# A change to a kernel

A Trainium2 kernel in raw Bass. Each change is traced through the code before it is run; then its result is given, and at the end why.

## The inputs

From the reference program:

~~~python
D_MODEL = 1024
BATCH = 1
SEQ = 1024
DEPTH = 1
DEC_BATCH = 8
DEC_SEQ = 1
PAST_LEN = 2048
PAGE_SIZE = 128
N_HEADS = 8
KV_HEADS = 2
HEADS_PER_GROUP = N_HEADS // KV_HEADS
HEAD_DIM = 64
Q_DIM = N_HEADS * HEAD_DIM
KV_DIM = KV_HEADS * HEAD_DIM
CMP_LEN = 32
CMP_STRIDE = 16
CMP_HID = 2 * HEAD_DIM
SEL_LEN = 64
N_SEL_BLOCKS = 16
WINDOW = 512
Q_BLOCK = 128
GM_GROUPS = 4
GM_CHUNK = 128
GM_DIM = D_MODEL // 2
GM_GROUP_DIM = GM_DIM // GM_GROUPS
D_FF = -(-8 * D_MODEL // (3 * 256)) * 256
PLE_DIM = 256
N_BUCKETS = 32
MAX_DISTANCE = 128
EPS = 1e-6
NEG_INF = -1e30
FORCE_SCORE = 1e6
IN_DIM = Q_DIM + 6 * KV_DIM + 3 * N_HEADS + 2 * GM_DIM + 2 * D_MODEL
kernel_name = 'nsa_gmlp_parallel_hybrid_step'
~~~

The reference program's inputs, by name, type and shape:

~~~text
x_prompt: float32 [1, 1024, 1024]
x_sample: float32 [8, 1, 1024]
cache_cmp_kv: float32 [1, 160, 128, 2, 2, 64]
cache_slc_kv: float32 [1, 160, 128, 2, 2, 64]
state_win_kv: float32 [1, 8, 512, 2, 2, 64]
page_table: int32 [8, 16]
p_prompt: float32 [1, 1, 1024, 256]
p_sample: float32 [1, 8, 1, 256]
rel_bias: float32 [32, 8]
ln_mix_pre: float32 [1, 1024]
w_in: float32 [1, 1024, 4376]
cmp_pe_k: float32 [1, 32, 64]
cmp_w1_k: float32 [1, 2048, 128]
cmp_w2_k: float32 [1, 128, 64]
cmp_pe_v: float32 [1, 32, 64]
cmp_w1_v: float32 [1, 2048, 128]
cmp_w2_v: float32 [1, 128, 64]
gm_ln_g: float32 [1, 512]
gm_ln_b: float32 [1, 512]
gm_ws: float32 [1, 4, 128, 128]
gm_bs: float32 [1, 4, 128]
w_branch_nsa: float32 [1, 512, 1024]
w_branch_gm: float32 [1, 512, 1024]
w_out: float32 [1, 1024, 1024]
ln_mix_post: float32 [1, 1024]
ln_ffn_pre: float32 [1, 1024]
w_ffn_gate: float32 [1, 1024, 2816]
w_ffn_up: float32 [1, 1024, 2816]
w_ffn_down: float32 [1, 2816, 1024]
ln_ffn_post: float32 [1, 1024]
w_ple: float32 [1, 256, 1024]
w_ple_gate: float32 [1, 1024, 1024]
ln_ple_post: float32 [1, 1024]
~~~

## The kernel

This version passes the check below. Parts that the changes do not touch are left out, as marked.

~~~python
from contextlib import ExitStack
import concourse.bass as bass
from concourse import mybir
F32 = mybir.dt.float32
F32R = mybir.dt.float32r
I32 = mybir.dt.int32
ALU = mybir.AluOpType
ACT = mybir.ActivationFunctionType
AX = mybir.AxisListType.X
P = 128
D = 1024
T = 1024
B = 8
N = T + B
NT = 3
NW = N // NT
DC = D // P
TT = T // P
FFN_PARTS = (6, 6, 5, 5)
FP = max(FFN_PARTS)
# ... lines 21 to 25 left out
NSEL = 33
# ... lines 27 to 35 left out
def tokens(ap):
    return ap.rearrange("p (n w) -> p n w", n=NT)
def chunks(ap, n):
    return ap.rearrange("p (c t) -> p c t", c=n)
class Core:
    pass
class Stage:
    def __init__(self, k, name):
        self.k, self.name, self.stack, self.mine = k, name, ExitStack(), []
# ... lines 45 to 47 left out
    def sems(self, names):
        new = [self.k.nc.alloc_semaphore(f"{self.name}_{n}") for n in names.split()]
        self.mine += new
        return new
# ... lines 52 to 58 left out
def build(nc, g, out, scratch, kept):
    with ExitStack() as ctx:
# ... lines 61 to 65 left out
        sizes = {"X": DC * N, "H": DC * N, "Z": 21360, "W": 2048, "CW": 4096}
        sb("slab", [P, sum(sizes.values()) + 8])
# ... lines 68 to 73 left out
        k.X = place("X", "X", [P, DC, N])
        k.HL = place("HL", "X", [P, DC, N], F32R)
# ... lines 76 to 80 left out
        k.XL = place("XL", "Z", [P, DC, N], F32R)
        k.W = place("W", "W", [P, 2, DC, P])
        k.CW = place("CW", "CW", [P, 4096])
        k.WS = place("WS", "CW", [P, 2, 2, DC, P], F32R)
        k.E = sb("E", [P, 5632])
        k.R1 = sb("R1", [P, N])
        k.ident = sb("ident", [P, P])
        k.ones = sb("ones", [P, P])
        k.gains = sb("gains", [P, 5, DC])
        k.gtok = sb("gtok", [P, TT, 24])
        k.gfm = sb("gfm", [24, B])
        k.pid = sb("pid", [P, B], I32)
        k.relb = sb("relb", [33, H])
        k.tiny = sb("tiny", [P, 16])
        k.kvtok = k.Z[:, 0:9 * KV].rearrange("p (t f) -> p t f", f=KV)
        o = 9 * KV
        k.Q = chunks(k.Z[:, o:o + 4 * N], 4)
        k.KT3 = chunks(k.Z[:, o + 3 * N:o + 6 * N], 3)
        o += 4 * N
        k.KT = chunks(k.Z[:, o:o + 2 * N], 2)
        o += 2 * N
        k.OG = chunks(k.Z[:, o:o + 4 * N], 4)
        o += 4 * N
        k.ON = chunks(k.Z[:, o:o + 4 * N], 4)
        k.ONr = k.Z[:, o:o + 4 * N]
        k.MT = chunks(k.Z[:, 0:8 * N], 8)
# ... lines 107 to 112 stand in the diff
        k.KC = k.E[:, 0:9 * P].rearrange("p (b n) -> p b n", b=9)
        k.VC = k.E[:, 9 * P:18 * P].rearrange("p (b n) -> p b n", b=9)
        k.QS8 = k.Hr[:, 8192:8256].rearrange("p (b h) -> p b h", b=B)
        k.OC = k.E[:, 5176:5240].rearrange("p (b h) -> p b h", b=B)
        k.BB = k.ON[:, 0:2, 0:704]
        k.S = samples(k.ONr[:, 2 * N:2 * N + 704])
        k.unit = k.ONr[:, 704:832]
        k.GT = k.ONr[:, 832:960]
        k.cmp_past = [k.ONr[:, 0:4096], k.Hr[:, 0:4096]]
        k.w1 = k.CW[:].rearrange("p (kv c m) -> p kv c m", kv=2, c=16)
        k.cmp_gathered = [ctx.enter_context(nc.semaphore(f"cmp_gathered_{i}")) for i in range(2)]
        k.w1_in = ctx.enter_context(nc.semaphore("w1_in"))
        k.kv_stored = ctx.enter_context(nc.semaphore("kv_stored"))
        xr = k.X[:].rearrange("p c t -> p (c t)")
        k.past = [x[:, 4096 * i:4096 * (i + 1)] for x in (xr, k.Hr) for i in range(2)]
        k.gathered = [ctx.enter_context(nc.semaphore(f"gathered_{i}")) for i in range(4)]
        k.NB = k.E[:, 2304:4352].rearrange("p (h j) -> p h j", h=H)
        k.BC = k.E[:, 4352:5304].rearrange("p (h m) -> p h m", h=H)
        k.WM = k.E[:, 5304:5432]
        k.used = []
        load_x(k)
        norm_stage(k, "norm1", k.X, spill=True)
        project_kv(k)
        project_quv(k)
        spatial_gate(k)
        compress(k)
        forget_semaphores(k)
        select_blocks(k)
        sample_attention(k)
        bias_tables(k)
        prompt_attention(k)
# ... lines 144 to 155 stand in the diff
    with Stage(k, "load") as st:
        xtok = k.Z[:, 0:9 * D].rearrange("p (t f) -> p t f", f=D)
        ps = st.psum("ps", [P, 4, 1024])
        x_in = st.sems(" ".join(f"x_in_{t}" for t in range(9)))
        eye_in, const_in, ones_set, transposed, copied, rel_in, rel_sub, pid_in, pid_mul = st.sems(
            "eye_in const_in ones_set transposed copied rel_in rel_sub pid_in pid_mul")
        pid1 = st.stack.enter_context(nc.sbuf_tensor("pid1", [P, B + 1], I32))
        far = st.stack.enter_context(nc.sbuf_tensor("far", [32, H], F32))
        block = st.block()
        @block.sync
        def _(sp):
            sp.dma_start(k.ident[:], g["eye"]).then_inc(eye_in, 16)
            for t in range(TT):
                sp.dma_start(xtok[:, t, :], g["x_prompt"][t * P:(t + 1) * P, :]).then_inc(x_in[t], 16)
            sp.dma_start(xtok[0:B, TT, :], g["x_sample"]).then_inc(x_in[TT], 16)
            for i, n in enumerate(("ln_mix_pre", "ln_mix_post", "ln_ffn_pre", "ln_ffn_post", "ln_ple_post")):
                sp.dma_start(k.gains[:, i, :], g[n].rearrange("a (c p) -> p (a c)", p=P),
                             allow_slow_non_contiguous=True).then_inc(const_in, 16)
            sp.wait_ge(const_in, 5 * 16)
        @block.scalar
        def _(act):
            act.dma_start(k.relb[0:32, :], g["rel_bias"]).then_inc(rel_in, 16)
            act.dma_start(far[:], g["rel_bias"][31:32, :].to_broadcast([32, H])).then_inc(rel_in, 16)
            for i in range(16):
                act.dma_start(pid1[8 * i:8 * i + 8, 0:B],
                              g["page_table"][:, i:i + 1].rearrange("b i -> i b").to_broadcast([8, B]),
# ... lines 182 to 184 left out
        def _(pool):
# ... lines 186 to 188 left out
            nc.gpsimd.tensor_tensor(k.pid[:], pid1[:, 0:B], pid1[:, B:B + 1].to_broadcast([P, B]),
                                    ALU.add).then_inc(pid_mul, 1)
            pool.wait_ge(pid_mul, 2)
        @block.tensor
        def _(pe):
            pe.wait_ge(eye_in, 16)
            for t in range(9):
                m = P if t < TT else B
                pe.wait_ge(x_in[t], 16)
                if t >= 4:
                    pe.wait_ge(copied, t - 3)
                for c in range(DC):
                    last = nc.tensor.transpose(ps[:, t % 4, c * P:c * P + m], xtok[0:m, t, c * P:(c + 1) * P],
                                               k.ident[0:m, 0:m])
                last.then_inc(transposed, 1)
        @block.vector
        def _(dve):
            nc.vector.memset(k.ones[:], 1.0 / D).then_inc(ones_set, 1)
            nc.vector.memset(k.relb[32:33, :], NEG).then_inc(ones_set, 1)
            for t in range(9):
                m = P if t < TT else B
                dve.wait_ge(transposed, t + 1)
                nc.vector.tensor_copy(k.X[:, :, t * P:t * P + m],
                                      ps[:, t % 4].rearrange("p (c t) -> p c t", c=DC)[:, :, 0:m]).then_inc(copied, 1)
            dve.wait_ge(rel_in, 32)
            nc.vector.tensor_tensor(k.relb[0:32, :], k.relb[0:32, :], far[:], ALU.subtract).then_inc(rel_sub, 1)
            dve.wait_ge(rel_sub, 1)
            dve.wait_ge(ones_set, 2)
            dve.wait_ge(copied, 9)
def forget_semaphores(k):
# ... lines 219 to 232 stand in the diff
        def adds_before(c, pool):
            return sum((x in on_pool) == pool for x in range(c + 1))
        block = st.block()
        @block.sync
        def _(sp):
            if spill:
                sp.dma_start(k.kept, k.X[:].rearrange("p c t -> p (c t)")).then_inc(spilled, 16)
# ... lines 240 to 246 stand in the diff
            act.wait_ge(inverse, 2)
# ... lines 248 to 260 stand in the diff
                else:
                    dve.wait_ge(summed, c)
                    nc.vector.tensor_tensor(ssq, ssq, sq[:, c % 2, :], ALU.add).then_inc(summed, 1)
            dve.wait_ge(mean, 1)
            nc.vector.tensor_scalar(tokens(rstd), ps[:, :, 0:NW], EPS, None, ALU.add).then_inc(inverse, 1)
            dve.wait_ge(inverse, 1)
            nc.vector.reciprocal(rstd, rstd).then_inc(inverse, 1)
            dve.wait_ge(root, 1)
            if residual is None:
                return
            gain = k.gains[:, residual, :]
            def add(c):
                dve.wait_ge(scaled, c + 1)
                nc.vector.tensor_tensor(k.X[:, c, :], onto[:, c, :], ring[:, c % 4, :], ALU.add).then_inc(added, 1)
            for c in range(DC):
                if c >= 4:
                    if c - 4 in on_pool:
                        dve.wait_ge(added_pool, adds_before(c - 4, True))
                    else:
                        dve.wait_ge(added, adds_before(c - 4, False))
                nc.vector.scalar_tensor_tensor(out=ring[:, c % 4, :], in0=src[:, c, :], scalar=gain[:, c:c + 1],
                                               in1=rstd, op0=ALU.mult, op1=ALU.mult).then_inc(scaled, 1)
                if c and c - 1 not in on_pool:
                    add(c - 1)
            add(DC - 1)
            dve.wait_ge(added, DC - len(on_pool))
        @block.gpsimd
        def _(pool):
            if residual is not None:
                for n, c in enumerate(on_pool):
                    pool.wait_ge(scaled, c + 1)
                    nc.gpsimd.tensor_tensor(k.X[:, c, :], onto[:, c, :], ring[:, c % 4, :], ALU.add).then_inc(added_pool, 1)
                pool.wait_ge(added_pool, len(on_pool))
class NormSplit:
    def __init__(self, k, st, gain, rstd):
        self.k, self.gain, self.rstd = k, gain, rstd
        self.scaled, self.hi_done, self.lo_done = st.sems("h_scaled h_hi h_lo")
        self.ring = chunks(k.E[:, 2 * N:5 * N], 3)
    def vector(self, dve):
        k, nc = self.k, self.k.nc
        def scale(c):
            if c >= 3:
                dve.wait_ge(self.lo_done, c - 2)
            nc.vector.scalar_tensor_tensor(out=self.ring[:, c % 3, :], in0=k.X[:, c, :], scalar=k.gains[:, self.gain, c:c + 1],
# ... lines 305 to 319 left out
def gemm_tile(k, acc, s, src, nk):
    for c in range(nk):
        for n in range(NT):
            last = k.nc.tensor.matmul(acc[:, s, n, 0:NW], k.W[:, s, c, :], src[:, c, n * NW:(n + 1) * NW],
                                      start=(c == 0), stop=(c == nk - 1))
    return last
def split_tile(k, acc, s, ws, hi, lo, nk, first=0, more=False, wait=None):
    for c in range(first, nk):
        if wait is not None:
            wait[0].wait_ge(wait[1], c + 1)
        for part, src in ((0, hi), (0, lo), (1, hi)):
            for n in range(NT):
                last = k.nc.tensor.matmul(acc[:, s, n, 0:NW], k.WS[:, ws, part, c, :], src[:, c, n * NW:(n + 1) * NW],
                                          start=(c == 0 and part == 0 and src is hi), stop=(c == nk - 1 and part == 1 and not more))
# ... lines 334 to 340 left out
def project_kv(k):
    nc, g, out, w = k.nc, k.g, k.out, k.g["w_in"]
    with Stage(k, "kv") as st:
        acc = st.psum("acc", [P, 2, NT, 512])
        tp = st.psum("tp", [P, 2, 512])
        mm_done, acc_free, evacuated, tr_done, tp_free, samples_copied, hi_done, split_done, slot_ok = st.sems(
            "mm_done acc_free evacuated tr_done tp_free samples_copied hi_done split_done slot_ok")
        tmp = chunks(k.E[:, 0:2 * N], 2)
# ... lines 349 to 382 left out
        def _(pe):
            pe.sem_inc(mm_done, 2)
            pe.sem_inc(tr_done, 6)
            with pe.Fori(0, 3) as i:
                for s in range(2):
                    pe.wait_ge(split_done, 2 * i + s + 3)
                    pe.wait_ge(acc_free, 2 * i + s + 1)
# ... lines 390 to 394 left out
            pe.wait_ge(acc_free, 7)
# ... lines 396 to 411 left out
        def _(act):
            act.sem_inc(acc_free, 2)
            h.scalar(act)
            with act.Fori(0, 3) as i:
                for s in range(2):
                    act.wait_ge(mm_done, 2 * i + s + 3)
                    act.wait_ge(tr_done, 6 * i + 3 * s + 3)
                    nc.scalar.activation(tokens(tmp[:, s, :]), acc[:, s, :, 0:NW], ACT.Copy).then_inc(evacuated, 1)
                    if s == 0:
                        nc.scalar.activation(tokens(k.KT3[:, i, :]), acc[:, s, :, 0:NW], ACT.Copy).then_inc(acc_free, 1)
                    else:
                        act.wait_ge(evacuated, 2 * i + s + 1)
                        act.sem_inc(acc_free, 1)
            act.wait_ge(mm_done, 9)
            act.wait_ge(tr_done, 6 + 15)
            nc.scalar.activation(tokens(tmp[0:24, 0, :]), acc[0:24, 0, :, 0:NW], ACT.Sigmoid).then_inc(evacuated, 1)
# ... lines 428 to 449 left out
def project_quv(k):
    nc, w = k.nc, k.g["w_in"]
    with Stage(k, "quv") as st:
        acc = st.psum("acc", [P, 2, NT, 512])
        tp = st.psum("tp", [P, 2, 512])
        mm_done, acc_free, tr_done, tp_free, hi_done, split_done, slot_ok = st.sems(
            "mm_done acc_free tr_done tp_free hi_done split_done slot_ok")
        tmp = chunks(k.ONr[:, 0:2 * N], 2)
# ... lines 458 to 476 left out
        def _(pe):
            pe.sem_inc(mm_done, 2)
            pe.sem_inc(tr_done, 6)
            with pe.Fori(0, 2) as i:
                for s in range(2):
                    pe.wait_ge(split_done, 2 * i + s + 3)
                    pe.wait_ge(acc_free, 2 * i + s + 1)
                    split_tile(k, acc, s, s, k.HH, k.HL, DC).then_inc(mm_done, 1)
            with pe.Fori(0, 2) as i:
                for s in range(2):
                    pe.wait_ge(split_done, 2 * i + s + 7)
                    pe.wait_ge(acc_free, 2 * i + s + 5)
                    split_tile(k, acc, s, s, k.HH, k.HL, DC).then_inc(mm_done, 1)
            with pe.Fori(0, 2) as i:
                for s in range(2):
                    pe.wait_ge(split_done, 2 * i + s + 11)
                    pe.wait_ge(acc_free, 2 * i + s + 9)
                    split_tile(k, acc, s, s, k.HH, k.HL, DC).then_inc(mm_done, 1)
                for s in range(2):
                    pe.wait_ge(acc_free, 2 * i + s + 2 + 8 + 1)
# ... lines 497 to 517 left out
        def _(act):
            act.sem_inc(acc_free, 2)
            with act.Fori(0, 2) as i:
                for s in range(2):
                    act.wait_ge(mm_done, 2 * i + s + 3)
                    nc.scalar.activation(tokens(k.Q[:, 2 * i + s, :]), acc[:, s, :, 0:NW], ACT.Copy,
                                         scale=HD ** -0.5).then_inc(acc_free, 1)
            with act.Fori(0, 2) as i:
                for s in range(2):
                    act.wait_ge(mm_done, 2 * i + s + 7)
                    nc.scalar.activation(tokens(k.OG[:, 2 * i + s, :]), acc[:, s, :, 0:NW],
                                         ACT.Gelu_apprx_tanh).then_inc(acc_free, 1)
            with act.Fori(0, 2) as i:
                for s in range(2):
                    act.wait_ge(mm_done, 2 * i + s + 11)
                    act.wait_ge(tr_done, 6 * i + 3 * s + 3)
                    nc.scalar.activation(tokens(tmp[:, s, :]), acc[:, s, :, 0:NW],
                                         ACT.Gelu_apprx_tanh).then_inc(acc_free, 1)
# ... lines 536 to 549 left out
def spatial_gate(k):
    nc, g, out = k.nc, k.g, k.out
    NG = 4
    with Stage(k, "gm") as st:
# ... lines 554 to 556 left out
        const_in, w_turned, w_masked, stats, norm, v_ready, mixed, biased, mixed_free, smp_t, smp, stores = st.sems(
# ... lines 558 to 612 left out
        def _(dve):
# ... lines 614 to 623 left out
            nc.vector.tensor_scalar(rs, mv[:, :, 1], EPS, None, ALU.add).then_inc(norm, 1)
# ... lines 625 to 640 left out
            for a, b, m in ((0, TT, P), (TT, 9, B)):
                v = k.vtok[0:m, a:b, :]
                last = nc.vector.tensor_tensor(v, v, bb[0:m, :].unsqueeze(1).to_broadcast([m, b - a, GM]), ALU.add)
                last.then_inc(stats if a == 0 else v_ready, 1)
            dve.wait_ge(stats, 31)
            for q in range(NG):
                dve.wait_ge(mixed, q + 1)
                nc.vector.tensor_tensor(mix[:, q % 2, :].rearrange("p (c t) -> p c t", c=TT),
                                        ps[:, q % 2].rearrange("p (c t) -> p c t", c=TT),
                                        bs[:, q, :].unsqueeze(1).to_broadcast([P, TT, P]), ALU.add).then_inc(mixed_free, 1)
# ... lines 651 to 653 left out
            for q in range(NG):
                nc.vector.tensor_scalar(vs[:, q, :], sp_[:, q * B:(q + 1) * B], w00[:, q:q + 1], bs[:, q, 0:1],
                                        ALU.mult, ALU.add).then_inc(smp, 1)
# ... lines 657 to 663 left out
def compress(k):
    nc, g = k.nc, k.g
    with Stage(k, "cmp") as st:
# ... lines 667 to 670 left out
        prompt_in, regrouped_k, regrouped_v, w_in, w2_cleared, w2_placed, pe_done, pe_copied, tr_done, tp_copied, pre_done, silu_done, kv_done, kv_copied = st.sems(
            "prompt_in regrouped_k regrouped_v w_in w2_cleared w2_placed pe_done pe_copied tr_done tp_copied pre_done silu_done kv_done kv_copied")
        G = [x.rearrange("p (r f) -> p r f", r=16) for x in k.cmp_past]
        RG = [k.W[:].rearrange("p a c m -> p (a c m)")[:, 0:2048], k.E[:, 3584:5632]]
        TR = k.Hr[:, 4096:8192].rearrange("p (kv c g n) -> p kv c g n", kv=2, c=8, g=2)
        w1 = k.w1
        sh = k.E[:, 2304:2816].rearrange("p (kv g n) -> p kv g n", kv=2, g=2)
        w2k = k.E[:, 2816:3072].rearrange("p (g m) -> p g m", g=2)
        w2v = k.E[:, 3072:3136]
        pos = k.E[:, 3136:3168].rearrange("p (kv c) -> p kv c", kv=2)
# ... lines 681 to 808 left out
def select_blocks(k):
    nc, g = k.nc, k.g
    R = B * H
    with Stage(k, "sel") as st:
        ps = st.psum("ps", [P, 8, 512])
        cleared, q_placed, const_in, scored, negated, exped, inverted, scaled, turned, turned_out, imp1, imp1_out, imp, imp_out, placed, out_c, ranked, row, widened, mask_turned, mask_out, bias_out, tables, cleared_self, oc_out, lg, qf = st.sems(
            "cleared q_placed const_in scored negated exped inverted scaled turned turned_out imp1 imp1_out imp imp_out placed "
# ... lines 816 to 832 left out
        SC = room(36, R)[:, 0:NSEL]
        before = room(NSEL * NSEL, R)
# ... lines 835 to 843 left out
        sq = "p (j i) -> p j i"
# ... lines 845 to 890 left out
        def _(dve):
            nc.vector.memset(QS, 0.0).then_inc(cleared, 1)
            nc.vector.memset(k.QS8, 0.0).then_inc(cleared, 1)
            nc.vector.tensor_copy(relb64.rearrange("p (b h) -> p b h", b=B), k.relb[:].unsqueeze(1).to_broadcast([33, B, H])).then_inc(lg, 1)
            dve.wait_ge(cleared, 2)
# ... lines 896 to 912 left out
            for i in range(2):
# ... lines 914 to 916 left out
                for x in (16, 21):
                    nc.vector.tensor_tensor(bb[0:B, :, x, :], own[:, 32 * i:32 * i + 32].rearrange("p (b h) -> p b h", h=H),
                                            ps[0:B, 2, 160:168].unsqueeze(1).to_broadcast([B, 4, H]), ALU.add).then_inc(tables, 1)
# ... lines 920 to 938 left out
            one = SC.unsqueeze(1).to_broadcast([R, NSEL, NSEL])
            other = SC.unsqueeze(2).to_broadcast([R, NSEL, NSEL])
            nc.vector.tensor_tensor(C1.rearrange(sq, j=NSEL), one, other, ALU.is_gt).then_inc(ranked, 1)
            nc.vector.tensor_tensor(C2.rearrange(sq, j=NSEL), one, other, ALU.is_equal).then_inc(ranked, 1)
# ... lines 943 to 945 left out
            nc.vector.tensor_tensor(C1, C1, C2, ALU.add).then_inc(ranked, 1)
            dve.wait_ge(ranked, 4)
            nc.vector.tensor_reduce(cnt, C1.rearrange(sq, j=NSEL), AX, ALU.add).then_inc(ranked, 1)
# ... lines 949 to 958 left out
            for i in range(2):
                nc.vector.tensor_tensor(samples(k.BB[:, i, :])[:, :, 0:16, :],
                                        ps[:, 2, 0:128].rearrange("p (r h) -> p r h", h=H).unsqueeze(1).to_broadcast([P, 4, 16, H]),
                                        MASK[:, 32 * i:32 * i + 32].rearrange("p (b h) -> p b h", h=H).unsqueeze(2)
                                        .to_broadcast([P, 4, 16, H]), ALU.add).then_inc(tables, 1)
# ... lines 964 to 972 left out
def sample_attention(k):
    nc, g = k.nc, k.g
    with Stage(k, "smp") as st:
# ... lines 976 to 979 left out
        win_in = st.sems(" ".join(f"win_in_{j}" for j in range(4)))
        tr_done, copied_even, copied_odd, scored, added, maxed, max_turned, max_out, diag, max_spread, centred, exped, summed, sum_spread, inverted, factor, p_ready, pv_done, o_cleared, o_copied, o_turned, o_done, turn_now = st.sems(
            "tr_done copied_even copied_odd scored added maxed max_turned max_out diag max_spread centred exped summed sum_spread "
            "inverted factor p_ready pv_done o_cleared o_copied o_turned o_done turn_now")
        copied = (copied_even, copied_odd)
        G = [x.rearrange("p (r f) -> p r f", r=16) for x in k.past]
        GW = k.CW[:].rearrange("p (j r f) -> p j r f", j=4, r=4)
        kT = k.E[:, 2304:2304 + 2048].rearrange("p (u n) -> p u n", u=4)
# ... lines 988 to 990 left out
        M1, dg, L1, F = (k.ONr[:, o + 64 * i:o + 64 * (i + 1)] for i in range(4))
# ... lines 992 to 1023 left out
        def _(pe):
            with pe.Fori(0, 2) as i:
                for u in range(20):
# ... lines 1027 to 1033 left out
                    for x in range(4):
                        src = G[j][:, 4 * q + x, 0:P] if q < 4 else GW[:, j, x, 0:P]
                        last = nc.tensor.transpose(tp[:, u % 4, x * P:(x + 1) * P], src, k.ident[:])
# ... lines 1037 to 1048 left out
                pe.wait_ge(summed, 2 * i + 2)
# ... lines 1050 to 1074 left out
        def _(dve):
# ... lines 1076 to 1078 left out
            with dve.Fori(0, 2) as i:
                def add(pair):
                    dve.wait_ge(scored, 4 * i + 2 * pair + 2)
                    x = k.S[:, 2 * pair:2 * pair + 2]
                    y = sc[:, pair, 0:352].rearrange("p (b c h) -> p b c h", b=2, h=H)
                    z = k.BB[:, bass.ds(i, 1), pair * 352:(pair + 1) * 352].rearrange("p a (b c h) -> p (a b) c h", b=2, h=H)
                    for c0, c1, m in ((0, 16, P), (17, 21, P), (16, 17, B), (21, 22, B)):
                        nc.vector.tensor_tensor(x[0:m, :, c0:c1, :], y[0:m, :, c0:c1, :], z[0:m, :, c0:c1, :], ALU.add).then_inc(added, 1)
                for u in range(1, 20, 2):
                    dve.wait_ge(tr_done, 20 * i + u + 1)
                    nc.vector.tensor_copy(kT[:, u % 4, :], tp[:, u % 4, :]).then_inc(copied_odd, 1)
                    if u == 13:
                        add(0)
                add(1)
# ... lines 1093 to 1105 left out
                for r, (c0, c1) in enumerate(parts):
                    nc.vector.tensor_reduce(L1.rearrange(by_branch, r=2, b=4)[:, r], pb[:, :, c0:c1, :].rearrange("p b c h -> p b h c"),
                                            AX, ALU.add).then_inc(summed, 1)
                dve.wait_ge(sum_spread, i + 1)
                nc.vector.reciprocal(F, misc[:, 64:128]).then_inc(inverted, 1)
                dve.wait_ge(inverted, i + 1)
                gates = k.GT.rearrange("p (r x) -> p r x", r=2)[:, :, bass.ds(32 * i, 32)]
                nc.vector.tensor_tensor(F.rearrange("p (r x) -> p r x", r=2), F.rearrange("p (r x) -> p r x", r=2), gates,
                                        ALU.mult).then_inc(factor, 1)
                dve.wait_ge(factor, i + 1)
                for r, (c0, c1) in enumerate(parts):
                    f = F[:, 32 * r:32 * r + 32].rearrange("p (b h) -> p b h", b=4).unsqueeze(2).to_broadcast([P, 4, c1 - c0, H])
# ... lines 1118 to 1123 left out
                for gr in range(2):
                    h0 = slice(gr * HD, (gr + 1) * HD)
                    nc.vector.tensor_tensor(k.ON[h0, :, bass.ds(4 * i + T, 4)],
                                            misc[h0, P:2 * P].rearrange("p (b h) -> p h b", b=4)[:, 4 * gr:4 * gr + 4, :],
                                            k.OC[h0, bass.ds(4 * i, 4), 4 * gr:4 * gr + 4].rearrange("p b h -> p h b"),
                                            ALU.add).then_inc(o_done, 1)
            dve.wait_ge(o_done, 4)
def bias_tables(k):
    nc, g = k.nc, k.g
    with Stage(k, "bias") as st:
        ps = st.psum("ps", [P, 4, 512])
        pc = st.psum("pc", [P, 512])
        const_in, repeated, row_done, row_out, shifted, turned_in, cmp_done, cmp_set, cmp_out, gates = st.sems(
# ... lines 1137 to 1182 left out
def prompt_attention(k):
    nc = k.nc
    with Stage(k, "att") as st:
# ... lines 1186 to 1189 left out
        q_ready, scored_s, scored_w, exp_s, exp_w, exp_c, biased, negated, factor, p_ready, pt_done, pt_copied, pv_done, o_copied, turn_cmp = st.sems(
# ... lines 1191 to 1204 left out
        x_back, = st.sems("x_back")
        block = st.block()
        @block.sync
        def _(sp):
            sp.dma_start(k.X[:].rearrange("p c t -> p (c t)"), k.kept).then_inc(x_back, 16)
# ... lines 1210 to 1271 left out
        def _(act):
            def exps(tile, c, gr):
# ... lines 1274 to 1276 left out
                for j, (done, src, dst) in enumerate((
# ... lines 1278 to 1281 left out
                    nc.scalar.activation(dst, src, ACT.Exp, bias=nm[gr][:, j:j + 1],
# ... lines 1283 to 1319 left out
        def _(dve):
# ... lines 1321 to 1326 left out
            def biases_and_maxima(tile, c, gr):
# ... lines 1328 to 1331 left out
                ab = (2 * c + gr) * adds + sum(8 * (3 + (x >= 4)) for x in range(t))
# ... lines 1333 to 1336 left out
                nc.vector.tensor_tensor(x, x, nb, ALU.add).then_inc(biased, 1)
# ... lines 1338 to 1342 left out
                nc.vector.tensor_tensor(x, x, nb, ALU.add).then_inc(biased, 1)
                if len(wb) == 5:
                    nc.vector.tensor_tensor(sW[:, 0:P], sW[:, 0:P], k.WM, ALU.add).then_inc(biased, 1)
                x = sW[:, CMP:CMP + NCP]
                a = 56 - 8 * t
                nc.vector.tensor_tensor(x, x, k.BC[:, hd, a:a + NCP].rearrange("p a m -> p (a m)"), ALU.add).then_inc(biased, 1)
# ... lines 1349 to 1383 left out
def merge(k):
    nc, g, w = k.nc, k.g, k.g["w_in"]
    with Stage(k, "merge") as st:
        acc = st.psum("acc", [P, 2, NT, 512])
        mm = st.sems("gates_done branch_done")
        sig, gated, merged, slot_open, hi_done, split_done, slot_ok = st.sems(
            "sig gated merged slot_open hi_done split_done slot_ok")
        SA = chunks(k.E[:, 0:2 * N], 2)
        TM = chunks(k.E[:, 2 * N:4 * N], 2)
# ... lines 1393 to 1412 left out
        def _(pe):
            pe.sem_inc(mm[0], 1)
            pe.sem_inc(mm[1], 1)
            with pe.Fori(0, 8) as m:
                for j in range(2):
# ... lines 1418 to 1421 left out
                    pe.wait_ge(gated, 2 * m + j + 2)
# ... lines 1423 to 1433 left out
        def _(act):
            act.sem_inc(sig, 2)
            h.scalar(act)
            with act.Fori(0, 8) as m:
                for j in range(2):
                    act.wait_ge(mm[0], 2 * m + j + 2)
                    act.wait_ge(gated, 2 * m + j + 1)
                    nc.scalar.activation(tokens(SA[:, j, :]), acc[:, 0, :, 0:NW], ACT.Sigmoid).then_inc(sig, 1)
        @block.vector
        def _(dve):
            dve.sem_inc(gated, 2)
            dve.sem_inc(merged, 1)
            h.vector(dve)
            with dve.Fori(0, 8) as m:
                dve.wait_ge(merged, m + 1)
                for j in range(2):
                    dve.wait_ge(sig, 2 * m + j + 3)
                    dve.wait_ge(mm[1], 2 * m + j + 2)
                    nc.vector.tensor_tensor(tokens(TM[:, j, :]), tokens(SA[:, j, :]), acc[:, 1, :, 0:NW], ALU.mult).then_inc(gated, 1)
                dve.wait_ge(gated, 2 * m + 4)
                nc.vector.tensor_tensor(k.MT[:, bass.ds(m, 1), :].rearrange("p a t -> p (a t)"), TM[:, 0, :], TM[:, 1, :],
                                        ALU.add).then_inc(merged, 1)
            dve.wait_ge(merged, 9)
def one(ap, m):
    return tokens(ap[:, bass.ds(m, 1), :].rearrange("p a t -> p (a t)"))
def out_projection(k):
    nc, g = k.nc, k.g
    with Stage(k, "out") as st:
# ... lines 1462 to 1467 stand in the diff
        block = st.block()
        @block.sync
        def _(sp):
            with sp.Fori(0, 4) as i:
                for s in range(2):
                    sp.wait_ge(split_done, 2 * i + s + 1)
                    sp.dma_start(k.W[:, s, :, :], weight(g["w_out"], (2 * i + s) * P)).then_inc(k.wfull[s], 16)
            sp.wait_ge(m_lo, DC)
            sp.dma_start(k.Z[:, 0:DC * N], k.kept).then_inc(x_back, 16)
            sp.wait_ge(x_back, 16)
        @block.gpsimd
        def _(pool):
            pool.sem_inc(split_done, 2)
            with pool.Fori(0, 4) as i:
                for s in range(2):
                    pool.wait_ge(k.wfull[s], 16 * i + base[s] + 16)
                    pool.wait_ge(mm_done, 2 * i + s + 1)
                    pool.sem_inc(slot_ok, 1)
                    split_weights(k, pool, s, s, DC, hi_done, 2 * i + s, split_done)
        @block.tensor
        def _(pe):
            pe.sem_inc(mm_done, 2)
            with pe.Fori(0, 4) as i:
                for s in range(2):
                    pe.wait_ge(split_done, 2 * i + s + 3)
                    pe.wait_ge(acc_free, 2 * i + s + 1)
                    split_tile(k, acc, s, s, k.HH, k.HL, DC, wait=(pe, m_lo) if s == 0 else None).then_inc(mm_done, 1)
        @block.scalar
        def _(act):
            act.sem_inc(acc_free, 2)
            for c in range(DC):
                nc.scalar.activation(k.HH[:, c, :], k.MT[:, c, :], ACT.Copy).then_inc(m_hi, 1)
            with act.Fori(0, 4) as i:
# ... lines 1501 to 1512 stand in the diff
        acc = st.psum("acc", [P, 2, NT, 512])
        gate_done, up_done, silu_done, gated, down_done, acc_free, hi_done, split_done, slot_ok, a_hi, a_lo, x_back = st.sems(
            "gate_done up_done silu_done gated down_done acc_free hi_done split_done slot_ok a_hi a_lo x_back")
        done = (gate_done, up_done)
        free = (silu_done, gated)
# ... lines 1518 to 1523 stand in the diff
            m0 = sum(FFN_PARTS[:p])
            parts.append((nf, m0, 2 * m0 + 8 * p, m0 + 4 * p, 8 * p))
        for s in range(2):
            k.wcount[s] += (sum(FFN_PARTS) + 4 * len(FFN_PARTS)) * 16
        block = st.block()
        @block.sync
        def _(sp):
            for nf, m0, t0, s0, d0 in parts:
                with sp.Fori(0, nf) as m:
                    for s in range(2):
                        sp.wait_ge(split_done, 2 * m + (t0 + s + 1))
                        sp.dma_start(k.W[:, s, :, :], weight(g[("w_ffn_gate", "w_ffn_up")[s]], m * P + m0 * P)).then_inc(k.wfull[s], 16)
                with sp.Fori(0, 4) as i:
                    for s in range(2):
                        sp.wait_ge(split_done, 2 * i + (t0 + 2 * nf + s + 1))
                        sp.dma_start(k.W[:, s, 0:nf, :], weight(g["w_ffn_down"][m0 * P:(m0 + nf) * P, :], (2 * i + s) * P)).then_inc(k.wfull[s], 16)
            sp.wait_ge(gate_done, sum(FFN_PARTS) + 1)
            sp.wait_ge(up_done, sum(FFN_PARTS) + 1)
            sp.dma_start(k.X[:].rearrange("p c t -> p (c t)"), k.kept).then_inc(x_back, 16)
            sp.wait_ge(x_back, 16)
        @block.gpsimd
        def _(pool):
            pool.sem_inc(split_done, 2)
            for nf, m0, t0, s0, d0 in parts:
                for s in range(2):
                    pool.wait_ge(k.wfull[s], base[s] + 16 * s0 + 16)
                    pool.wait_ge(down_done, d0 + s + 1)
                    split_weights(k, pool, s, s, DC, hi_done, t0 + s, split_done)
                with pool.Fori(1, nf) as m:
                    for s in range(2):
                        pool.wait_ge(k.wfull[s], 16 * m + (base[s] + 16 * s0 + 16))
                        pool.wait_ge(done[s], m + (m0 + 1))
                        pool.sem_inc(slot_ok, 1)
                        split_weights(k, pool, s, s, DC, hi_done, 2 * m + (t0 + s), split_done)
                for s in range(2):
                    pool.wait_ge(k.wfull[s], base[s] + 16 * (s0 + nf) + 16)
                    pool.wait_ge(done[s], m0 + nf + 1)
                    split_weights(k, pool, s, s, nf, hi_done, t0 + 2 * nf + s, split_done)
                with pool.Fori(1, 4) as i:
                    for s in range(2):
                        pool.wait_ge(k.wfull[s], 16 * i + (base[s] + 16 * (s0 + nf) + 16))
                        pool.wait_ge(down_done, 2 * i + (d0 + s + 1))
                        pool.sem_inc(slot_ok, 1)
                        split_weights(k, pool, s, s, nf, hi_done, 2 * i + (t0 + 2 * nf + s), split_done)
        @block.tensor
        def _(pe):
# ... lines 1570 to 1572 left out
            for nf, m0, t0, s0, d0 in parts:
                for s in range(2):
                    pe.wait_ge(split_done, t0 + s + 3)
                    pe.wait_ge(acc_free, d0 + s + 1)
                    split_tile(k, acc, s, s, k.HH, k.HL, DC, wait=(pe, h.lo_done) if t0 + s == 0 else None).then_inc(done[s], 1)
                with pe.Fori(1, nf) as m:
                    for s in range(2):
                        pe.wait_ge(split_done, 2 * m + (t0 + s + 3))
                        pe.wait_ge(free[s], m + (m0 + 1))
                        split_tile(k, acc, s, s, k.HH, k.HL, DC).then_inc(done[s], 1)
                for s in range(2):
                    pe.wait_ge(split_done, t0 + 2 * nf + s + 3)
                    pe.wait_ge(free[s], m0 + nf + 1)
                    if s == 0:
                        pe.wait_ge(a_lo, m0 + nf)
                        split_tile(k, acc, s, s, k.AH, k.AL, nf - 1, more=True)
                        pe.wait_ge(a_lo, m0 + nf + 1)
                        split_tile(k, acc, s, s, k.AH, k.AL, nf, first=nf - 1).then_inc(down_done, 1)
                    else:
                        split_tile(k, acc, s, s, k.AH, k.AL, nf).then_inc(down_done, 1)
                with pe.Fori(1, 4) as i:
                    for s in range(2):
                        pe.wait_ge(split_done, 2 * i + (t0 + 2 * nf + s + 3))
                        pe.wait_ge(acc_free, 2 * i + (d0 + s + 1))
                        split_tile(k, acc, s, s, k.AH, k.AL, nf).then_inc(down_done, 1)
        @block.scalar
        def _(act):
            act.sem_inc(silu_done, 1)
            act.sem_inc(acc_free, 2)
            h.scalar(act)
            for nf, m0, t0, s0, d0 in parts:
                with act.Fori(0, nf) as m:
                    act.wait_ge(gate_done, m + (m0 + 2))
                    act.wait_ge(gated, m + (m0 + 1))
                    nc.scalar.activation(tokens(SL), acc[:, 0, :, 0:NW], ACT.Silu).then_inc(silu_done, 1)
                    act.wait_ge(gated, m + (m0 + 2))
                    nc.scalar.activation(one(k.AH, m), tokens(GU), ACT.Copy).then_inc(a_hi, 1)
                if d0 == 0:
                    with act.Fori(0, 4) as i:
# ... lines 1612 to 1617 stand in the diff
            dve.sem_inc(a_lo, 1)
            h.vector(dve)
            for nf, m0, t0, s0, d0 in parts:
                with dve.Fori(0, nf) as m:
                    dve.wait_ge(silu_done, m + (m0 + 2))
                    dve.wait_ge(up_done, m + (m0 + 2))
                    dve.wait_ge(a_lo, m + (m0 + 1))
# ... lines 1625 to 1630 stand in the diff
                            dve.wait_ge(down_done, 2 * i + (d0 + s + 3))
# ... lines 1632 to 1638 stand in the diff
        acc = st.psum("acc", [P, 2, NT, 512])
        tp = st.psum("tp", [P, 2, 512])
        p_in, tr_done, tr_copied, gate_done, e_done, sig, gated, hi_done, split_done, slot_ok, x_hi, x_lo = st.sems(
            "p_in tr_done tr_copied gate_done e_done sig gated hi_done split_done slot_ok x_hi x_lo")
# ... lines 1643 to 1648 stand in the diff
        block = st.block()
        @block.sync
        def _(sp):
            sp.dma_start(ptok[:, 0:TT, :], g["p_prompt"].rearrange("(t p) f -> p t f", p=P)).then_inc(p_in, 16)
            sp.dma_start(ptok[0:B, TT, :], g["p_sample"]).then_inc(p_in, 16)
            with sp.Fori(0, 8) as m:
                sp.wait_ge(split_done, m + 1)
                sp.dma_start(k.W[:, 0, 0:8, :], weight(g["w_ple_gate"], m * P)).then_inc(k.wfull[0], 16)
                sp.wait_ge(e_done, m + 1)
                sp.dma_start(k.W[:, 1, 0:2, :], weight(g["w_ple"], m * P)).then_inc(k.wfull[1], 16)
        @block.tensor
        def _(pe):
            pe.sem_inc(gate_done, 1)
            pe.sem_inc(e_done, 1)
            pe.wait_ge(p_in, 32)
            for c in range(2):
                for q in range(3):
                    n = 3 * c + q
                    if n >= 2:
                        pe.wait_ge(tr_copied, n - 1)
                    if q < 2:
                        for t in range(4):
                            last = nc.tensor.transpose(tp[:, n % 2, t * P:(t + 1) * P], ptok[:, 4 * q + t, c * P:(c + 1) * P], k.ident[:])
                    else:
                        last = nc.tensor.transpose(tp[:, n % 2, 0:B], ptok[0:B, TT, c * P:(c + 1) * P], k.ident[0:B, 0:B])
                    last.then_inc(tr_done, 1)
            pe.wait_ge(tr_copied, 6)
            with pe.Fori(0, 8) as m:
                pe.wait_ge(split_done, m + 2)
                pe.wait_ge(sig, m + 1)
                split_tile(k, acc, 0, 0, k.HH, k.XL, DC, wait=(pe, x_lo)).then_inc(gate_done, 1)
                pe.wait_ge(k.wfull[1], 16 * m + base[1] + 16)
                pe.wait_ge(gated, m + 1)
                gemm_tile(k, acc, 1, pT, 2).then_inc(e_done, 1)
        @block.gpsimd
        def _(pool):
            pool.sem_inc(split_done, 1)
            with pool.Fori(0, 8) as m:
                pool.wait_ge(k.wfull[0], 16 * m + base[0] + 16)
                pool.wait_ge(gate_done, m + 1)
                pool.sem_inc(slot_ok, 1)
                split_weights(k, pool, 0, 0, DC, hi_done, m, split_done)
        @block.scalar
        def _(act):
            act.sem_inc(sig, 1)
            for c in range(DC):
                nc.scalar.activation(k.HH[:, c, :], k.X[:, c, :], ACT.Copy).then_inc(x_hi, 1)
            with act.Fori(0, 8) as m:
# ... lines 1697 to 1702 stand in the diff
            for c in range(DC):
                dve.wait_ge(x_hi, c + 1)
                nc.vector.tensor_tensor(k.XL[:, c, :], k.X[:, c, :], k.HH[:, c, :].bitcast(F32), ALU.subtract).then_inc(x_lo, 1)
            for c in range(2):
                for q in range(3):
                    n = 3 * c + q
# ... lines 1709 to 1719 stand in the diff
        ps = st.psum("ps", [P, 4, 1024])
        turned, copied, stores = st.sems("turned copied stores")
        yt = k.Z[:, 0:9 * D].rearrange("p (t f) -> p t f", f=D)
        block = st.block()
        @block.tensor
        def _(pe):
            for t in range(9):
                m = P if t < TT else B
                if t >= 4:
                    pe.wait_ge(copied, t - 3)
                for c in range(DC):
                    last = nc.tensor.transpose(ps[0:m, t % 4, c * P:(c + 1) * P], k.X[:, c, t * P:t * P + m], k.ident[:])
                last.then_inc(turned, 1)
        @block.vector
        def _(dve):
            for t in range(9):
                m = P if t < TT else B
                dve.wait_ge(turned, t + 1)
                nc.vector.tensor_copy(yt[0:m, t, :], ps[0:m, t % 4, :]).then_inc(copied, 1)
        @block.sync
        def _(sp):
            for t in range(9):
                sp.wait_ge(copied, t + 1)
                if t < TT:
                    sp.dma_start(k.out["y_p"][t * P:(t + 1) * P, :], yt[:, t, :]).then_inc(stores, 16)
                else:
# ... lines 1746 to 1823 left out
~~~

## The check

Each version is built for the chip and then run in the instruction-level simulator with its race detector on. The run must end, and the outputs must be finite and agree with the reference within bounds. A version can fail by a data race, a semaphore race, a deadlock, NaN or inf, wrong values, a read of memory that it has not written, or a refusal by the build. The simulator fills memory that was never written with NaN and refuses most reads of bytes that still belong to an earlier tile.

## Change 1, to the kernel above

~~~diff
--- before.py
+++ after.py
@@ -107,6 +107,8 @@
         k.MX = chunks(k.Z[:, 8 * N:16 * N], 8)
         k.MTX = k.MT
         k.F = chunks(k.Z[:, 2 * FP * N:(2 * FP + 8) * N], 8)
+        k.sq = chunks(k.E[:, 2 * N:4 * N], 2)
+        k.ssq = k.E[:, 4 * N:5 * N]
         k.wfull = [ctx.enter_context(nc.semaphore(f"weights_full_{i}")) for i in range(2)]
         k.wcount = [0, 0]
         k.vtok = k.E[:, 0:9 * GM].rearrange("p (t f) -> p t f", f=GM)
@@ -144,12 +146,12 @@
         forget_semaphores(k)
         merge(k)
         out_projection(k)
-        norm_stage(k, "mix_post", k.MX, residual=1, onto=k.MT)
+        norm_stage(k, "mix_post", k.MX, residual=1, onto=k.MT, known=True)
         norm_stage(k, "ffn_pre", k.X, spill=True)
         ffn(k)
-        norm_stage(k, "ffn_post", k.F, residual=3, onto=k.X)
+        norm_stage(k, "ffn_post", k.F, residual=3, onto=k.X, known=True)
         ple(k)
-        norm_stage(k, "ple_post", k.F, residual=4, onto=k.X)
+        norm_stage(k, "ple_post", k.F, residual=4, onto=k.X, known=True)
         store_y(k)
 def load_x(k):
     nc, g = k.nc, k.g
@@ -219,14 +221,30 @@
     k.nc.clear_and_free_semaphores(k.used)
     k.nc.all_engine_barrier()
     k.used = []
-def norm_stage(k, name, src, residual=None, onto=None, spill=False):
+class SquareSum:
+    def __init__(self, k, st):
+        self.k = k
+        self.go, self.squared, self.summed = st.sems("ssq_go ssq_squared ssq_summed")
+    def start(self, dve):
+        dve.sem_inc(self.summed, 1)
+        dve.wait_ge(self.summed, 1)
+        self.k.nc.vector.memset(self.k.ssq, 0.0).then_inc(self.summed, 1)
+    def square(self, act, chunk, m, s):
+        act.wait_ge(self.summed, m + 1)
+        act.sem_inc(self.go, 1)
+        self.k.nc.scalar.activation(tokens(self.k.sq[:, s, :]), chunk, ACT.Square).then_inc(self.squared, 1)
+    def add(self, dve, m, s):
+        k = self.k
+        dve.wait_ge(self.squared, m + 1)
+        dve.wait_ge(self.summed, m + 2)
+        k.nc.vector.tensor_tensor(k.ssq, k.ssq, k.sq[:, s, :], ALU.add).then_inc(self.summed, 1)
+def norm_stage(k, name, src, residual=None, onto=None, spill=False, known=False):
     nc = k.nc
     with Stage(k, name) as st:
         ps = st.psum("ps", [P, NT, 512])
         squared, summed, mean, inverse, root, scaled, added_pool, added, spilled = st.sems(
             "squared summed mean inverse root scaled added_pool added spilled")
-        sq = chunks(k.E[:, 2 * N:4 * N], 2)
-        ssq = k.E[:, N:2 * N]
+        sq, ssq = k.sq, k.ssq
         rstd = k.R1[:] if name == "norm1" else k.E[:, 0:N]
         ring = chunks(k.E[:, N:5 * N], 4)
         on_pool = (0, 2, 3, 5, 6)
@@ -240,7 +258,7 @@
                 sp.wait_ge(spilled, 16)
         @block.scalar
         def _(act):
-            for c in range(DC):
+            for c in range(0 if known else DC):
                 if c >= 2:
                     act.wait_ge(summed, c - 1)
                 nc.scalar.activation(sq[:, c % 2, :], src[:, c, :], ACT.Square).then_inc(squared, 1)
@@ -248,13 +266,14 @@
             nc.scalar.activation(rstd, rstd, ACT.Sqrt).then_inc(root, 1)
         @block.tensor
         def _(pe):
-            pe.wait_ge(summed, DC)
+            if not known:
+                pe.wait_ge(summed, DC)
             for n in range(NT):
                 last = nc.tensor.matmul(ps[:, n, 0:NW], k.ones[:], ssq[:, n * NW:(n + 1) * NW], start=True, stop=True)
             last.then_inc(mean, 1)
         @block.vector
         def _(dve):
-            for c in range(DC):
+            for c in range(0 if known else DC):
                 dve.wait_ge(squared, c + 1)
                 if c == 0:
                     nc.vector.tensor_copy(ssq, sq[:, 0, :]).then_inc(summed, 1)
@@ -1462,6 +1481,7 @@
         acc = st.psum("acc", [P, 2, NT, 512])
         mm_done, acc_free, hi_done, split_done, slot_ok, m_hi, m_lo, x_back = st.sems(
             "mm_done acc_free hi_done split_done slot_ok m_hi m_lo x_back")
+        squares = SquareSum(k, st)
         base = list(k.wcount)
         for s in range(2):
             k.wcount[s] += 4 * 16
@@ -1501,12 +1521,19 @@
                 for s in range(2):
                     act.wait_ge(mm_done, 2 * i + s + 3)
                     nc.scalar.activation(one(k.MX, 2 * i + s), acc[:, s, :, 0:NW], ACT.Copy).then_inc(acc_free, 1)
+                    act.wait_ge(acc_free, 2 * i + s + 3)
+                    squares.square(act, one(k.MX, 2 * i + s), 2 * i + s, s)
             act.wait_ge(acc_free, 10)
         @block.vector
         def _(dve):
             for c in range(DC):
                 dve.wait_ge(m_hi, c + 1)
                 nc.vector.tensor_tensor(k.HL[:, c, :], k.MT[:, c, :], k.HH[:, c, :].bitcast(F32), ALU.subtract).then_inc(m_lo, 1)
+            squares.start(dve)
+            with dve.Fori(0, 4) as i:
+                for s in range(2):
+                    squares.add(dve, 2 * i + s, s)
+            dve.wait_ge(squares.summed, DC + 2)
 def ffn(k):
     nc, g = k.nc, k.g
     with Stage(k, "ffn") as st:
@@ -1518,6 +1545,7 @@
         SL = k.E[:, 0:N]
         GU = k.E[:, N:2 * N]
         h = NormSplit(k, st, 2, k.E[:, 0:N])
+        squares = SquareSum(k, st)
         base = list(k.wcount)
         parts = []
         for p, nf in enumerate(FFN_PARTS):
@@ -1612,6 +1640,11 @@
                         for s in range(2):
                             act.wait_ge(down_done, 2 * i + s + 3)
                             nc.scalar.activation(one(k.F, 2 * i + s), acc[:, s, :, 0:NW], ACT.Copy).then_inc(acc_free, 1)
+                if nf + m0 == sum(FFN_PARTS):
+                    with act.Fori(0, 4) as i:
+                        for s in range(2):
+                            act.wait_ge(acc_free, 2 * i + (d0 + s + 3))
+                            squares.square(act, one(k.F, 2 * i + s), 2 * i + s, s)
         @block.vector
         def _(dve):
             dve.sem_inc(gated, 1)
@@ -1625,6 +1658,9 @@
                     nc.vector.tensor_tensor(tokens(GU), tokens(SL), acc[:, 1, :, 0:NW], ALU.mult).then_inc(gated, 1)
                     dve.wait_ge(a_hi, m + (m0 + 1))
                     nc.vector.tensor_tensor(one(k.AL, m), tokens(GU), one(k.AH, m).bitcast(F32), ALU.subtract).then_inc(a_lo, 1)
+                last_part = nf + m0 == sum(FFN_PARTS)
+                if last_part:
+                    squares.start(dve)
                 if d0:
                     with dve.Fori(0, 4) as i:
                         for s in range(2):
@@ -1632,7 +1668,10 @@
                             dve.wait_ge(acc_free, 2 * i + (d0 - 8 + s + 3))
                             nc.vector.tensor_tensor(one(k.F, 2 * i + s), one(k.F, 2 * i + s), acc[:, s, :, 0:NW],
                                                     ALU.add).then_inc(acc_free, 1)
+                            if last_part:
+                                squares.add(dve, 2 * i + s, s)
             dve.wait_ge(acc_free, 8 * len(parts) + 2)
+            dve.wait_ge(squares.summed, DC + 2)
 def ple(k):
     nc, g = k.nc, k.g
     with Stage(k, "ple") as st:
@@ -1643,6 +1682,7 @@
         ptok = k.E[:, 2 * N:2 * N + 9 * 256].rearrange("p (t f) -> p t f", f=256)
         pT = chunks(k.Z[:, 8 * N:10 * N], 2)
         SA = k.E[:, 0:N]
+        squares = SquareSum(k, st)
         base = list(k.wcount)
         for s in range(2):
             k.wcount[s] += 8 * 16
@@ -1697,6 +1737,8 @@
                 act.wait_ge(gate_done, m + 2)
                 act.wait_ge(gated, m + 1)
                 nc.scalar.activation(tokens(SA), acc[:, 0, :, 0:NW], ACT.Sigmoid).then_inc(sig, 1)
+                act.wait_ge(gated, m + 2)
+                squares.square(act, one(k.F, m), m, 0)
         @block.vector
         def _(dve):
             dve.sem_inc(gated, 1)
@@ -1709,11 +1751,14 @@
                     dve.wait_ge(tr_done, n + 1)
                     a, w = (q * 512, 512) if q < 2 else (T, B)
                     nc.vector.tensor_copy(pT[:, c, a:a + w], tp[:, n % 2, 0:w]).then_inc(tr_copied, 1)
+            squares.start(dve)
             with dve.Fori(0, 8) as m:
                 dve.wait_ge(sig, m + 2)
                 dve.wait_ge(e_done, m + 2)
                 nc.vector.tensor_tensor(one(k.F, m), tokens(SA), acc[:, 1, :, 0:NW], ALU.mult).then_inc(gated, 1)
+                squares.add(dve, m, 0)
             dve.wait_ge(gated, 9)
+            dve.wait_ge(squares.summed, DC + 2)
 def store_y(k):
     nc = k.nc
     with Stage(k, "store") as st:
~~~

### Trace

1. Hunks in order.
- `build`: new views `k.sq` = E[2N:4N], `k.ssq` = E[4N:5N]. With N=1032 these are columns 2064..4128 and 4128..5160 of 5632.
- The three residual `norm_stage` calls gain `known=True`.
- New class `SquareSum`, with semaphores `ssq_go`, `ssq_squared`, `ssq_summed`. In `norm_stage`, `ssq` moves from E[N:2N] to E[4N:5N].
- `norm_stage`: under `known` the Square loop, the PE wait and the DVE sum loop go.
- `out_projection`: squares of MX on ACT, sums on DVE.
- `ffn`: the same over F in the last part.
- `ple`: the same, always with slot 0.

2. `norm_stage` layout. `ring = chunks(k.E[:, N:5 * N], 4)`, so ring slot 3 is now `ssq`, and slots 1 and 2 are `sq`. Could a ring write destroy `ssq` before PE reads it? The first ring write follows `dve.wait_ge(root, 1)`. `root` follows the Sqrt after `act.wait_ge(inverse, 2)`, whose increments follow `dve.wait_ge(mean, 1)`, and `mean` is raised by the last PE matmul over `ssq`. Matmuls complete in program order by the Trainium skill's tensor-engine page, so all three reads are finished. `rstd` at E[0:N] or R1 is disjoint. In the unknown stages the DVE sum starts with `tensor_copy(ssq, sq[:, 0, :])`, so `ssq` is written there before any read.

3. Removed waits under `known`. `pe.wait_ge(summed, DC)` goes together with its increments. PE then reads `ssq` with no wait inside the stage, so the producer must be finished at the end of the preceding stage. All three producers end with `dve.wait_ge(squares.summed, DC + 2)`. Count: `sem_inc` 1, memset 1, eight adds, total 10 = DC+2. The stage exit itself is in left-out lines; the reads of X, MX and F by the norm stages already need data from earlier blocks to be visible there. `k.ssq` is the same view on both sides, and no stage stands between each producer and its norm stage.

4. `SquareSum` with alternating slots, in `out_projection`. `start`: summed becomes 1, the DVE sees it, the memset raises it to 2.
- m=0: `act.wait_ge(summed, 1)`, writes slot 0, squared 1. The add waits squared 1 and summed 2, giving 3.
- m=1: waits summed 2, writes slot 1, which nobody has used.
- m=2: waits summed 3, so add 0 has read slot 0.
- m=7: waits summed 8, so add 5 has read slot 1.

The adds wait `summed >= m + 2`, which covers the same-engine read-after-write of `ssq`. Only the DVE raises `summed`; only ACT raises `squared`. `go` is raised and never waited on.

5. `out_projection` data. `acc_free` starts at 2; the copy of chunk m=2i+s raises it to m+3. ACT waits `2 * i + s + 3` before the Square, so MX chunk m is written. Chunk 7: acc_free 10, matching the old final wait. Does a cycle arise? The DVE reaches `start` after eight HL subtractions fed by `m_hi`, which ACT issues before its loop. PE needs only acc_free and `m_lo`; neither waits for a sum. No cycle. The printed buffers in this stage are in Z, X, W, WS and HH, and `kept` lands in Z[0:8N] while MX is Z[8N:16N].

6. `ffn` selection. Parts have nf+m0 = 6, 12, 17, 22; only the last equals `sum(FFN_PARTS)`, with d0 = 24, so `if d0` holds too. acc_free: initial 2, eight per part. The F add of chunk m raises it to 24+m+3, and ACT waits `2 * i + (d0 + s + 3)`: 27 for m=0, 34 for m=7. The final constant 34 agrees. The DVE raises acc_free before its `squares.add`, so PE and ACT can go on while the add waits for `squared`. No cycle.

7. `ffn` memory. SL and GU lie at E[0:2N], disjoint from sq and ssq. NormSplit's ring, E[2N:5N], does coincide with them. Is it still read? `h.vector` and `h.scalar` come before all parts; the first tile has `wait=(pe, h.lo_done)` up to 8. The last part's `gated` and `a_lo` come long after PE consumed those results, and each low part needs its high part. The ring is dead by `start`. ACT's own first Square waits summed 1, issued after that DVE work.

8. `ple` memory. `ptok` = E[2064:4368] overlaps slot 0 and the first 240 columns of ssq. Can `start` overwrite ptok too early? The DVE has waited `tr_done` up to 6 before its last `pT` copy, and all PE reads of ptok are complete at 6. `start` follows in DVE order, and Square 0 waits summed 1. SA at E[0:N] is disjoint; pT is Z[8N:10N], F is Z[12N:20N].

9. `ple` slots. `squares.square(act, one(k.F, m), m, 0)` reuses slot 0 each trip. For m=1 the wait is summed >= 2, which the memset alone meets; add 0 would give 3. Can Square 1 overwrite slot 0 while add 0 reads it? There is another wait just before: `act.wait_ge(gated, m + 2)` = 3. gated: initial 1, F chunk 0 gives 2, F chunk 1 gives 3. On the DVE the order is F0, add 0, F1, so F1's increment comes from an instruction queued behind add 0. The Trainium skill states that VectorE is strict FIFO, and that an engine-attached update fires at the instruction's completion; its VectorE page adds that the next op does not start until the pipe empties. That page warns that this does not make a same-engine read-after-write safe, and that an unheld next op starts earlier. Here the case is a read by add 0 followed by a cross-engine write after F1 has entirely completed, which the FIFO covers. A middle trip, m=4: gated 6 means F4 is complete, after add 3. m=7: gated 9, after add 6. The protection is indirect: it relies on DVE order and not on add's own count.

10. `ple` progress. Trip 0: sigmoid gives sig 2; PE finishes e_done 2; the DVE writes F0, gated 2; ACT squares; add 0 sees squared 1. Trip 1: ACT's gate_done 3 comes from PE, which waits only sig 2. PE's second `gemm_tile` waits gated 2. Nothing waits on `summed` except ACT and DVE, and each has its supplier earlier. Trip 7 ends with gated 9, summed 10.

11. Operand legality. Square reads and writes fp32 SBUF on ScalarE, with both operands [P, 3, 344] through `tokens`. The adds are fp32 SBUF on VectorE from partition 0. Summation from 0.0 in chunk order gives the same finite value as the former copy start. Nine new semaphores are few against the 256 on the core, of which some are reserved.

12. Weighing. Counts, aliases and progress close. The riskiest new access is the slot-0 reuse in `ple`, closed by `act.wait_ge(gated, m + 2)` together with the FIFO order of the DVE; a detector that refused to credit that order would report a data race. The forecast is that the version passes.

Verdict before the run: it passes the check (chance of passing: 73 in 100).

### Result

The version passed the check.

## Why change 1 passed

A near version failed with a semaphore race:

~~~text
SemaphoreRace: Activation (I-8465) waits for semaphore $132 out_ssq_summed >= 1, which can be met by DVE (I-8504) (incremented it to 1) and also by DVE (I-8505) (incremented it to 2): on hardware the wait may pass after either.
~~~

From that version to this one:

~~~diff
--- before.py
+++ after.py
@@ -225,10 +225,12 @@
     def __init__(self, k, st):
         self.k = k
-        self.cleared, self.squared, self.summed = st.sems("ssq_cleared ssq_squared ssq_summed")
+        self.go, self.squared, self.summed = st.sems("ssq_go ssq_squared ssq_summed")
     def start(self, dve):
+        dve.sem_inc(self.summed, 1)
+        dve.wait_ge(self.summed, 1)
         self.k.nc.vector.memset(self.k.ssq, 0.0).then_inc(self.summed, 1)
-        dve.sem_inc(self.summed, 1)
     def square(self, act, chunk, m, s):
         act.wait_ge(self.summed, m + 1)
+        act.sem_inc(self.go, 1)
         self.k.nc.scalar.activation(tokens(self.k.sq[:, s, :]), chunk, ACT.Square).then_inc(self.squared, 1)
     def add(self, dve, m, s):
~~~

The place most easily broken is `SquareSum.start`, where `summed` takes two DVE increments. `act.wait_ge(self.summed, m + 1)` first asks for 1. In this version `dve.sem_inc(self.summed, 1)` comes first and `dve.wait_ge(self.summed, 1)` stands before the memset. The memset's increment can therefore only be the second: 1 comes from the `sem_inc` alone and 2 from the memset alone. Each `add` then waits for `summed` at m + 2, so later values also have one possible source.

The near version had the memset with `.then_inc(self.summed, 1)`, then `dve.sem_inc`, with no wait between. The message says that Activation's wait for `out_ssq_summed >= 1` could be met by I-8504 or I-8505; these are the memset and the `sem_inc`, since every other increment of `summed` is an `add`'s and the first `add` waits for 2. The rule behind the message: a wait races when an increment that it did not count could also meet it and is ordered neither after the wait nor after the increments that it counted. The PSUM page of the Trainium skill supports it: a sequencer instruction can fire while an earlier engine instruction is still in flight, so DVE program order did not fix which came first.

The diff also adds `act.sem_inc(self.go, 1)`. No printed line waits on `go`; its separate effect was not run.

In `ple`, the reused slot 0 is kept safe by `act.wait_ge(gated, m + 2)`, since chunk m is written behind add m − 1 on the DVE.

On a chip. No chip run of this version is shown, and a pass in the simulator leaves that open.

The trace in hindsight. The forecast was right. Step 4 decided it: `summed` "becomes 1, the DVE sees it, the memset raises it to 2". It did not ask what would happen with the `sem_inc` behind the memset and no wait between, and the last step ranked the `ple` reuse above it.

Step 5 is false in "PE needs only acc_free and `m_lo`": PE also waits `split_done` at `2 * i + s + 3`. Step 10 is false in "waits only sig 2": for m=1 PE also waits `split_done` 3 and `x_lo`. Step 5 is also false in "neither waits for a sum": ACT raises `acc_free` for chunk m + 1 only behind chunk m's `act.wait_ge(self.summed, m + 1)`. `split_done` follows PE's earlier tiles and so inherits such waits, while `x_lo` does not. The sums waited for belong to earlier chunks, so progress holds.

Step 3 rested partly on the left-out stage exit. The pass settles, for the simulator, the doubt over crediting DVE order in step 9.

To carry over. When a fresh semaphore gets an engine instruction's increment and then a bare `sem_inc` on the same engine, check that a wait or an explicit drain stands between them, or that the increment which another engine's wait does not count is ordered after that wait, so that the two cannot both meet it.
